# A change to a kernel

A Trainium2 kernel in raw Bass. Each change is traced through the code before it is run; then its result is given, and at the end why.

## The inputs

From the reference program:

~~~python
D_MODEL = 1024
BATCH = 1
SEQ = 2048
DEPTH = 1
N_MIXERS = 2
NORM_EPS = 1e-6
GLA_HEADS = 4
GLA_DK = D_MODEL // 2
GLA_DV = D_MODEL
GLA_DK_HEAD = GLA_DK // GLA_HEADS
GLA_DV_HEAD = GLA_DV // GLA_HEADS
GLA_RANK = 16
GLA_TAU = 16.0
GLA_CHUNK = 64
GLA_IN = 2 * GLA_DK + GLA_DV + GLA_RANK + GLA_DV
DSW_HEADS = 16
DSW_HEAD_DIM = D_MODEL // DSW_HEADS
DSW_WIDTH = DSW_HEADS * DSW_HEAD_DIM
DSW_GROUPS = ((128, 1), (512, 4), (2048, 16))
N_GROUPS = len(DSW_GROUPS)
DSW_IN = N_GROUPS * 3 * DSW_WIDTH + DSW_WIDTH
REL_BUCKETS = 32
REL_MAX_DIST = 2048
D_MIX = D_MODEL
M_HEADS = 4
M_DH = 96
M_W = M_HEADS * M_DH
M_CHUNK = 64
M_CONV = 4
A_HEADS = 6
A_KV = 2
A_DH = 64
A_W = A_HEADS * A_DH
A_KVW = A_KV * A_DH
WINDOW = 128
S_HEADS = 4
S_DH = 64
S_W = S_HEADS * S_DH
S_BLOCK = 128
EPS = 1e-6
SPLITS = (M_W, M_W, M_HEADS, M_HEADS, M_W,
          A_W, A_KVW, A_KVW, A_W,
          S_W, S_W, S_W, S_W)
N_IN = int(sum(SPLITS))
_drawn_inputs = setup_inputs
def setup_inputs(seed=0):
    out = dict(first_inputs(seed))
    for name, value in second_inputs(seed + 1).items():
        if name != "x":
            out[name + "_2"] = value
    return out
def setup_inputs(seed=0):
    import zlib
    import numpy as np
    out = dict(_drawn_inputs(seed))
    spreads = {}
    factors = {'g_post_2': 4.102,
     'm_conv_b_2': 6.072,
     'm_b_i_2': 64.0,
     'm_b_f_2': 24.224,
     'm_norm_g_2': 5.266,
     'm_skip_2': 8.0,
     'a_sinks_2': 25.303}
    for name, (base, spread) in spreads.items():
        noise = np.random.default_rng([zlib.crc32(name.encode()), seed]).standard_normal(out[name].shape)
        drawn = base * np.exp(spread * noise) if base else spread * noise
        out[name] = __import__('jax').numpy.asarray(drawn.astype(out[name].dtype))
    for name, factor in factors.items():
        out[name] = (out[name] * factor).astype(out[name].dtype)
    return out
~~~

## The kernel

This version passes the check below. Parts that the changes do not touch are left out, as marked.

~~~python
from contextlib import ExitStack
import concourse.bass as bass
from concourse import mybir
ALU = mybir.AluOpType
ACT = mybir.ActivationFunctionType
AX = mybir.AxisListType
F32 = mybir.dt.float32
BF16 = mybir.dt.bfloat16
U32 = mybir.dt.uint32
P = 128
S = 2048
D = 1024
T = 128
NT = S // T
KB = D // P
EPS = 1e-6
# ... lines 17 to 20 left out
CH = 64
# ... lines 22 to 24 left out
GA = 32
# ... lines 26 to 28 left out
    def __init__(self, eng, sem, base):
        self.eng, self.sem, self.base, self.n = eng, sem, base, 0
# ... lines 31 to 34 left out
def phase_semaphores(nc, ctx, prefix):
    held = []
    def sem(name):
        held.append(nc.alloc_semaphore(prefix + name))
        return held[-1]
# ... lines 40 to 44 left out
def gla_phase(nc, x, c, ada_w, ada_b, ada_b_cols, norm_g, w_in, w_alpha, b_alpha, norm_h, w_out, final_g, x1,
              w_all, h_hi, h_lo, mod, all_in, w_2, c_2_row, w_mod_t, b_mod_2, g_pre_2, w2_hi, w2_lo):
    with ExitStack() as ctx:
        def sb(name, shape, dt=F32):
            return ctx.enter_context(nc.sbuf_tensor("g_" + name, shape, dt))
        sem = phase_semaphores(nc, ctx, "g_")
# ... lines 51 to 54 left out
        wo_hi, wo_lo = wo_hl[:, 0], wo_hl[:, 1]
# ... lines 56 to 62 left out
        used = [0]
        def carve(n):
            at = used[0]
            used[0] += n
            assert used[0] <= NS * GIN
            return arena[:, at:at + n]
# ... lines 69 to 92 left out
        cols = sb("cols", [P, 200])
# ... lines 94 to 104 left out
        bal_col, eps_col, one_col = cols[:, 64:68], cols[:, 68:69], cols[:, 69:70]
# ... lines 106 to 112 left out
        O, KV = [O0, O1], [KV0, KV1]
# ... lines 114 to 122 left out
        q_in = [sem(f"q_in{n}") for n in range(KB)]
        ring_in = [sem(f"ring_in{n}") for n in range(8)]
        x_in = [sem(f"x_in{n}") for n in range(2)]
# ... lines 126 to 146 left out
        def slot(j):
            return piece[:, j % 2 * W2P:(j % 2 + 1) * W2P]
# ... lines 149 to 160 left out
            def wait(name, v):
                if not (isinstance(v, int) and v <= 0):
                    sp.wait_ge(s[name], v)
# ... lines 164 to 309 left out
            def wait(name, v):
                if not (isinstance(v, int) and v <= 0):
                    act.wait_ge(s[name], v)
# ... lines 313 to 470 left out
            def wait(name, v):
                if not (isinstance(v, int) and v <= 0):
                    dve.wait_ge(s[name], v)
# ... lines 474 to 706 left out
        def _(pe):
            def wait(name, v):
                if not (isinstance(v, int) and v <= 0):
                    pe.wait_ge(s[name], v)
# ... lines 711 to 724 left out
            pe.wait_ge(s["consts_ready"], 1)
# ... lines 726 to 730 left out
            def sum_modulation():
                for n in range(16):
                    pe.wait_ge(s["mod_acc"], KB * (n // 8 + 1))
                    ins = pe.matmul(KV0[:, n:n + 1], acc[:, n * P:(n + 1) * P], ones[:, 0:1], start=(n == 0), stop=(n == 15),
                                    skip_group_check=True)
# ... lines 736 to 769 left out
            def low_rank():
                cs = slice(A0, A0 + GA)
                for half in range(2):
                    for l, r in ((wi_hi, h_hi), (wi_hi, h_lo), (wi_lo, h_hi)):
                        for j in range(4):
                            kb = 4 * half + j
                            ins = pe.matmul(A[j * GA:(j + 1) * GA, 0:T], l[:, kb, cs], r[:, kb, :],
                                            start=(half == 0 and l is wi_hi and r is h_hi), stop=(half == 1 and l is wi_lo),
                                            skip_group_check=True, tile_position=(0, j * GA))
                ins.then_inc(s["glr_done"], 1)
            def tile(i, par, first=False, last=False):
# ... lines 781 to 820 left out
                for h in range(GH):
                    keys, queries = slice(h * T, h * T + CH), slice(h * T + CH, (h + 1) * T)
# ... lines 823 to 862 left out
MH, MD = 4, 96
MW = MH * MD
MB = MW // P
PIECES = [(h, b) for h in range(MH) for b in range(h * MD // P, ((h + 1) * MD - 1) // P + 1)]
TAPS = 4
AH, AKV, AD = 6, 2, 64
AG = AH // AKV
AW = AH * AD
WINDOW = 128
SH, SD = 4, 64
SW = SH * SD
FROW = 32
PARTS = [("i", MH), ("pad", FROW - MH), ("f", MH), ("u", MW), ("mz", MW), ("aq", AW), ("ak", AKV * AD), ("mv", MW),
         ("av", AKV * AD), ("az", AW), ("sq", SW), ("sk", SW), ("sz", SW), ("sv", SW)]
C0 = {n: sum(w for _, w in PARTS[:k]) for k, (n, _) in enumerate(PARTS)}
NIN = sum(w for _, w in PARTS)
W2_GROUPS = (C0["mz"], MW, AW + AKV * AD, MW + AKV * AD, AW, 2 * SW, 2 * SW)
assert sum(W2_GROUPS) == NIN
W2 = NIN + D + FROW - MH
# ... lines 882 to 885 left out
N_SIDE = N_W2 + N_MOD
assert N_SIDE == PER_TILE * (NT - 2)
# ... lines 888 to 894 stand in the diff
        w_hi, w_lo = (w_all[:, n * KB * NIN:(n + 1) * KB * NIN].rearrange("p (k n) -> p k n", k=KB) for n in range(2))
        SIZE = 23800
        arena = sb("arena", [P, SIZE])
        used = [0]
        def carve(n, dt=F32):
            at = used[0]
            used[0] += n if dt == F32 else n // 2
            assert used[0] <= SIZE, used[0]
            v = arena[:, at:used[0]]
            return v if dt == F32 else v.bitcast(dt)
# ... lines 905 to 907 left out
        z_sb, e_sb = [carve(1024) for _ in range(2)], carve(1024)
        u_sb = carve3(MB, T + TAPS - 1)
        cv, ec, cu, skc = (carve3(MB, T) for _ in range(4))
        ct = ec
        va, vw = carve3(MH, MD + 1), carve3(MH, MD + 1)
        qT, kT, k_tok = carve3(MH, T), carve3(MH, T), carve3(MH, MD)
        dx = carve3(MH, T)
        C_st = [carve3(MH, MD + 1) for _ in range(NC)]
        nb, hh = carve3(MH, MD + 1), carve3(MH, MD)
        ym = carve3(MB, T)
        ym_hl = carve(2 * MB * T, BF16).rearrange("p (s b t) -> p s b t", s=2, b=MB)
        q_st = carve(AKV * AG * T, BF16).rearrange("p (g n) -> p g n", g=AKV)
        k_st = carve(2 * AKV * T, BF16).rearrange("p (s g t) -> p s g t", s=2, g=AKV)
        k_lo = carve(2 * AKV * T, BF16).rearrange("p (s g t) -> p s g t", s=2, g=AKV)
        av = carve(AKV * AD)
        av_hl = carve(2 * 3 * AKV * AD, BF16).rearrange("p (v s n) -> p v s n", v=2, s=3)
        sc = carve3(AH, 2 * T)
        ya = carve(AG * T)
        ya_hl = carve(2 * AG * T, BF16).rearrange("p (s n) -> p s n", s=2)
        sqk, sv = carve(2 * SW), carve(SW)
        sqk_hl = carve(4 * SW, BF16).rearrange("p (s n) -> p s n", s=2)
        rows = carve(10 * T)[0:MH, :].rearrange("p (n t) -> p n t", n=10)
# ... lines 930 to 943 left out
        cols = sb("cols", [P, 176])
        at = [0]
# ... lines 946 to 950 left out
        eps_col, one_col, floor_col, ssx, lnx, rsx = (col(1) for _ in range(6))
# ... lines 952 to 968 left out
        sem = phase_semaphores(nc, ctx, "m_")
        s = {n: sem(n) for n in names}
        x_in = [sem(f"x_in{n}") for n in range(2)]
# ... lines 972 to 980 left out
            def wait(name, v):
                if not (isinstance(v, int) and v <= 0):
                    eng.wait_ge(s[name], v)
# ... lines 984 to 988 left out
        def _(sp):
# ... lines 990 to 992 left out
            for n, (h, b) in enumerate(PIECES):
                at, end = max(h * MD, b * P), min((h + 1) * MD, (b + 1) * P)
                for dst, src in ((wq_sb, wq), (wk_sb, wk)):
                    small.append((dst[at - b * P:end - b * P, n, :], src[h, at - h * MD:end - h * MD, :]))
            assert len(small) == SMALL
# ... lines 998 to 1010 stand in the diff
                    sp.dma_start(xs[:, 1 - par, :], x1[(i + 1) * T:(i + 2) * T, :]).then_inc(x_in[1 - par], 16)
                if first:
                    sp.dma_start(gate_d.rearrange("(b p) -> p b", p=P), mod[:, 16:24], allow_slow_non_contiguous=True)\
# ... lines 1014 to 1017 left out
                for g in range(2):
                    ps = slice(g * SD, (g + 1) * SD)
# ... lines 1020 to 1042 stand in the diff
            wait = waiter(pool)
            n_pre = [0]
            def pre(ins):
                n_pre[0] += 1
                ins.then_inc(s["pool_pre"], 1)
                pool.wait_ge(s["pool_pre"], n_pre[0])
# ... lines 1049 to 1055 left out
            pre(pool.affine_select(out=ident[:], in_=ident[:], compare_op=ALU.not_equal, fill=1.0, base=0,
                                   pattern=[[-1, P]], channel_multiplier=1))
# ... lines 1058 to 1060 left out
            pre(pool.affine_select(out=sel_f[:], in_=sel_f[:], compare_op=ALU.not_equal, fill=1.0, base=0,
                                   pattern=[[-1, MH], [0, P]], channel_multiplier=1))
# ... lines 1063 to 1065 left out
            pre(pool.affine_select(out=maskneg[:], in_=maskneg[:], compare_op=ALU.is_ge, fill=MASKED, base=0,
                                   pattern=[[1, T]], channel_multiplier=-1))
            for v in (u_sb, C_st[0], m_0):
                pool.memset(v, 0.0)
            pool.memset(va[:, :, MD:MD + 1], 1.0).then_inc(s["consts_ready"], 1)
            pool.wait_ge(s["consts_ready"], 1)
# ... lines 1072 to 1075 left out
            pre(pool.affine_select(out=bias, in_=bias, compare_op=ALU.is_ge, fill=MASKED, base=WINDOW,
                                   pattern=[[0, AH], [-1, 2 * T]], channel_multiplier=1))
            pool.affine_select(out=bias, in_=bias, compare_op=ALU.is_ge, fill=MASKED, base=-1,
                               pattern=[[0, AH], [1, 2 * T]], channel_multiplier=-1).then_inc(s["bias_ready"], 1)
            pool.wait_ge(s["consts_in"], 16 * SMALL)
# ... lines 1081 to 1087 left out
            def split_ym(i):
                pool.wait_ge(s["ym_done"], i + 1)
                wait("ym_out", 16 * i)
                pool.tensor_tensor(ym_hl[:, 0], ym, wide1(T), ALU.mult).then_inc(s["ym_split"], 1)
                pool.wait_ge(s["ym_split"], 2 * i + 1)
                pool.tensor_tensor(ym_hl[:, 1], ym, ym_hl[:, 0], ALU.subtract).then_inc(s["ym_split"], 1)
            def split_ya(i):
                pool.wait_ge(s["ya_done"], i + 1)
                wait("ya_out", 16 * i)
                pool.tensor_tensor(ya_hl[:, 0], ya, ones[:].broadcast_to([P, AG * T]), ALU.mult).then_inc(s["ya_split"], 1)
                pool.wait_ge(s["ya_split"], 2 * i + 1)
                pool.tensor_tensor(ya_hl[:, 1], ya, ya_hl[:, 0], ALU.subtract).then_inc(s["ya_split"], 1)
            def tile(i, par, half, first, last):
# ... lines 1101 to 1119 left out
                slot = i % 3
# ... lines 1121 to 1123 left out
                pool.tensor_tensor(av_hl[:, 1, slot, :], av, av_hl[:, 0, slot, :], ALU.subtract).then_inc(s["av_lo"], 1)
# ... lines 1125 to 1127 left out
                wait("sq_out", 64 * i)
                wait("sk_out", 64 * i)
                pool.tensor_tensor(sqk_hl[:, 0], sqk, ones[:].broadcast_to([P, 2 * SW]), ALU.mult)\
                    .then_inc(s["sqk_split"], 1)
                pool.wait_ge(s["sqk_split"], 2 * i + 1)
# ... lines 1133 to 1138 stand in the diff
        @block.scalar
        def _(act):
            wait = waiter(act)
            act.preload_act_table_set("natural_log_exp_and_others")
            def x_stats(i, par, half, link):
                act.wait_ge(x_in[par], 16 * (half + par))
# ... lines 1145 to 1167 left out
            def weights(i, first):
                act.wait_ge(s["max_done"], i + 1)
                act.activation(es, es, ACT.Exp)
                for n in range(AH):
                    at = sc[:, n, T if first else 0:2 * T]
                    ins = act.activation(at, at, ACT.Exp, bias=ngm[:, n:n + 1], accum_out=sm[:, n:n + 1])
                ins.then_inc(s["p_done"], 1)
            def tile(i, par, half, first, last):
# ... lines 1176 to 1182 left out
                act.activation(ft, ft, ACT.Ln, bias=one_col[0:MH]).then_inc(s["gate_abs"], 1)
                wait("silu_done", i)
                wait("sz_out", 16 * (i - 1) if not first else 0)
# ... lines 1186 to 1223 left out
                act.activation(sqk[:, 0:SW], G1[:, 0:SW], ACT.Copy, scale=SD ** -0.5).then_inc(s["sqk_copied"], 1)
                act.activation(sqk[:, SW:2 * SW], G1[:, SW:2 * SW], ACT.Copy).then_inc(s["sqk_copied"], 1)
# ... lines 1226 to 1235 left out
                wait("sv_out", 16 * i)
                act.activation(sv, G1[:, 0:SW], ACT.Copy).then_inc(s["sv_copied"], 1)
# ... lines 1238 to 1245 left out
            act.wait_ge(s["consts_ready"], 1)
            all_tiles(tile)
        @block.vector
        def _(dve):
# ... lines 1250 to 1297 left out
            def window_out(i, par):
# ... lines 1299 to 1301 left out
                dve.tensor_tensor(ya, B6[:, 0:AG * T], z_sb[par][:, 384:768], ALU.mult).then_inc(s["ya_done"], 1)
# ... lines 1303 to 1421 left out
        def _(pe):
# ... lines 1423 to 1443 left out
            pe.wait_ge(s["consts_ready"], 1)
# ... lines 1445 to 1465 left out
            def p_times_v(i, first):
# ... lines 1467 to 1470 left out
                for n, (half, v, p) in enumerate(terms):
                    slot = (i if half else i - 1) % 3
                    for g in range(AKV):
                        gs = slice(g * AD, (g + 1) * AD)
                        ins = pe.matmul(B6[gs, 0:AG * T].rearrange("p (j t) -> p j t", j=AG), av_hl[:, v, slot, gs],
                                        pT[:, p, g, :, half, :], start=(n == 0), stop=(n == len(terms) - 1),
                                        skip_group_check=True)
# ... lines 1478 to 1484 left out
            def window_scores(i, par, first):
                for head in range(AH):
                    g, j = head // AG, head % AG
                    ps, js = slice(g * AD, (g + 1) * AD), slice(j * T, (j + 1) * T)
                    for half in range(1 if first else 0, 2):
                        slot = par if half else 1 - par
                        at = (head % 2) * 2 * T + half * T
# ... lines 1492 to 1495 left out
            def tile(i, par, half, first, last):
# ... lines 1497 to 1542 left out
                if first:
                    pe.wait_ge(s["consts_in"], 16 * SMALL)
# ... lines 1545 to 1597 left out
                if not last:
# ... lines 1599 to 1602 left out
            turn_h(NT - 1)
NY = (MW + AW + SW) // P
# ... lines 1605 to 1618 stand in the diff
        zs = [sb(f"zs{n}", [P, 512]) for n in range(NH)]
# ... lines 1620 to 1629 stand in the diff
        y_sb = sb("y_sb", [P, UNITS, 512])
# ... lines 1631 to 1653 stand in the diff
                if v > 0:
                    eng.wait_ge(s[name], v)
            return wait
        COUNT = [UNITS * (n + 1) for n in range(NP2)]
        BASE = [sum(COUNT[:n]) for n in range(NP2 + 1)]
        NU = BASE[NP2]
        LAST = NP2 - 1
# ... lines 1661 to 1673 left out
        at = 0
        for step in range(START, STEPS):
            room = (len(blocks) * (step + 1 - START)) // (STEPS - START) + 1
            n_here = 0
            while at < len(blocks) and at < room + 8 and n_here < 2:
# ... lines 1679 to 1683 left out
                y_at.setdefault(step, []).append(blocks[at])
                at += 1
                n_here += 1
        tail_blocks = blocks[at:]
        def y_end(step):
            return [(n, k) for n, k, b in y_at.get(step, []) if b == (NY if n < LAST else EARLY) - 1]
# ... lines 1690 to 1722 stand in the diff
                    sp.dma_start(xr[n % 2][:, tt, :], x1[rows, :]).then_inc(s["x_in"], 16)
            def store(n):
                for tt in range(2):
                    rows = slice((2 * n + tt) * T, (2 * n + tt + 1) * T)
                    if n < LAST:
                        sp.wait_ge(s["y_used"], 4 * n + 2 * (tt + 1))
# ... lines 1729 to 1757 stand in the diff
                    sp.wait_ge(s["x_out"], 32 * (n - 2))
                    load_x(n - 1)
            for n in range(NP2 - 3, NP2):
                store(n)
                if n == NP2 - 3:
                    sp.wait_ge(s["x_out"], 32 * (n + 1))
                    load_x(NP2 - 1)
            sp.wait_ge(s["x_out"], 32 * NP2)
# ... lines 1766 to 1788 stand in the diff
                pool.wait_ge(s["y_scaled"], 4 * n + 2 * tt + h + 1)
                pool.tensor_tensor(xr[n % 2][:, tt, half], xr[n % 2][:, tt, half], y_sb[:, 2 * tt + h, :], ALU.add)\
                    .then_inc(s["y_used"], 1)
            for step in range(STEPS + 6):
                g, k = step - SOFT, (step - SOFT) % UNITS
                if 0 <= g < NU:
                    pool.wait_ge(s["sp_done"], g + 1)
                    wait("cs_done", g - NH + 3)
                    pool.tensor_tensor(hi[g % NH][:], sp_[k], one_col.broadcast_to([P, 512]), ALU.mult).then_inc(s["hi_done"], 1)
# ... lines 1798 to 1800 left out
                            y_add(n, k // 2, h)
        @block.scalar
# ... lines 1803 to 1809 stand in the diff
                if unit(g)[3]:
                    act.wait_ge(s["z_read"], g + 1)
                    act.activation(ab[k], zs[g % NH][:], ACT.Abs).then_inc(s["abs_done"], 1)
                else:
                    act.wait_ge(s["z_done"], g + 1)
                    act.activation(ab[k], Z[g % NZ][:], ACT.Abs).then_inc(s["abs_done"], 1)
# ... lines 1816 to 1818 left out
                act.activation(ab[k], ab[k], ACT.Ln, bias=one_col).then_inc(s["ln_done"], 1)
# ... lines 1820 to 1823 left out
            def ys_high(n):
                act.wait_ge(s["ys_done"], n + 1)
                wait("y_done", UNITS * (n - SIDES + 1))
                act.activation(ys_hi[n % SIDES][:].rearrange("p b t -> p (b t)"), ys, ACT.Copy).then_inc(s["ys_hi_done"], 1)
# ... lines 1828 to 1868 left out
            for k in range(UNITS):
                y_square(LAST, k)
# ... lines 1871 to 1877 stand in the diff
            def heads2(v):
                return v.rearrange("p (h t) -> p h t", h=2)
            def z_copy(g):
                n, u, k, diagonal, pair = unit(g)
                wait("arg_done", g - NH + 1)
                dve.wait_ge(s["z_done" if diagonal else "abs_done"], g + 1)
# ... lines 1884 to 1889 left out
            def softplus(g):
# ... lines 1891 to 1894 left out
                dve.scalar_tensor_tensor(sp_[k], zs[g % NH][:], 0.0, ab[k], ALU.max, ALU.add).then_inc(s["sp_done"], 1)
            def low(g):
                dve.wait_ge(s["hi_done"], g + 1)
                dve.tensor_tensor(lo[g % NH][:], sp_[g % UNITS], hi[g % NH][:], ALU.subtract).then_inc(s["lo_done"], 1)
            def exponent(g):
                k = g % UNITS
                dve.wait_ge(s["cs_done"], g + 1)
                wait("av_done", g - 3)
                dve.tensor_tensor(ar[k][:], zs[g % NH][:], C[k % 2][:], ALU.subtract).then_inc(s["arg_done"], 1)
# ... lines 1904 to 1912 stand in the diff
                dve.wait_ge(s["ys_hi_done"], n + 1)
                dve.tensor_tensor(ys_lo[side][:].rearrange("p b t -> p (b t)"), ys,
                                  ys_hi[side][:].rearrange("p b t -> p (b t)"), ALU.subtract).then_inc(s["ys_lo_done"], 1)
# ... lines 1916 to 1920 left out
            def y_scale(n, tt, halves=(0, 1)):
                dve.wait_ge(s["row_done"], 1)
                dve.wait_ge(s["y_stat"], 2 * n + tt + 1)
                for h in halves:
                    half = slice(h * 512, (h + 1) * 512)
                    yt = y_sb[:, 2 * tt + h, :]
                    dve.scalar_tensor_tensor(yt, yt, rsy[:, tt:tt + 1], gp_row[:, half], ALU.mult, ALU.mult)\
                       .then_inc(s["y_scaled"], 1)
                    if n == LAST:
                        dve.wait_ge(s["x_in"], 32 * (n + 1))
                        dve.wait_ge(s["y_scaled"], 4 * n + 2 * tt + h + 1)
                        dve.tensor_tensor(xr[n % 2][:, tt, half], xr[n % 2][:, tt, half], yt, ALU.add).then_inc(s["y_last"], 1)
            for step in range(STEPS):
                if 0 <= step - SUMS < NU:
                    exponent(step - SUMS)
# ... lines 1936 to 1964 left out
            for tt in range(2):
                y_scale(LAST, tt)
# ... lines 1967 to 1977 stand in the diff
                wait("abs_done", g - NZ + 1)
                for j in range(2):
# ... lines 1980 to 1986 stand in the diff
                n, u, k, diagonal, pair = unit(g)
                bank = C[k % 2]
                pe.wait_ge(s["lo_done"], g + 1)
                wait("arg_done", g - 1)
# ... lines 1991 to 2000 stand in the diff
                if u == 0:
                    wait("ys_done", n)
                if u == 0 and n < 5:
                    pe.wait_ge(v_in[n], 16)
# ... lines 2005 to 2011 left out
            def y_product(n, k, b, first, last):
                side, tt, h = n % SIDES, k // 2, k % 2
                ts, cs = slice(tt * T, (tt + 1) * T), slice(h * 512, (h + 1) * 512)
# ... lines 2015 to 2021 left out
                else:
                    y_hi, y_lo = (v[side][:, b - EARLY, ts] for v in (ys_hi, ys_lo))
                pe.matmul(bank[:], y_hi, wo_hi[:, b, cs], start=first, stop=False)
                pe.matmul(bank[:], y_hi, wo_lo[:, b, cs], start=False, stop=False)
                ins = pe.matmul(bank[:], y_lo, wo_hi[:, b, cs], start=False, stop=last)
                if last:
                    ins.then_inc(s["y_done"], 1)
# ... lines 2029 to 2037 stand in the diff
                y_product(n, k, b, b == 0, b == (NY if n < LAST else EARLY) - 1)
# ... lines 2039 to 2057 left out
def build(nc, a, out):
    def dram(name, shape, dt=F32):
        return nc.dram_tensor(name, shape, dt, kind="Internal").ap()
    x1 = dram("x1", [S, D])
    ym_d, ya_d = dram("ym_d", [NT * P, 2 * MB * T], BF16), dram("ya_d", [NT * P, 2 * AG * T], BF16)
    sq_d, sk_d = dram("sq_d", [NT * SD, 2 * SH * T], BF16), dram("sk_d", [NT * P, SH * T], BF16)
    sv_d, sz_d = dram("sv_d", [S, SW]), dram("sz_d", [S, SW])
    w2_hi, w2_lo, gate_d = dram("w2_hi", [D, W2], BF16), dram("w2_lo", [D, W2], BF16), dram("gate_d", [D])
    with ExitStack() as ctx:
        w_all = ctx.enter_context(nc.sbuf_tensor("w_all", [P, 2 * KB * NIN], BF16))
        h_hi = ctx.enter_context(nc.sbuf_tensor("h_hi", [P, KB, T], BF16))
        h_lo = ctx.enter_context(nc.sbuf_tensor("h_lo", [P, KB, T], BF16))
        mod = ctx.enter_context(nc.sbuf_tensor("mod", [P, 3 * KB], F32))
        sem = phase_semaphores(nc, ctx, "x_")
        all_in = [sem(f"all_in{n}") for n in range(len(W2_GROUPS))]
        gla_phase(nc, a["x"], a["c_cols"], a["ada_w"], a["ada_b"], a["ada_b_cols"], a["norm_g_cols"], a["gla_w_in"],
# ... lines 2074 to 2083 stand in the diff
         ('b_mod_2', 0, 3 * D, P), ('g_pre_2', 0, D, P), ('m_conv_w_2', 0, TAPS * MW, P),
         ('m_conv_b_2', 0, MW, P), ('m_norm_g_2', 0, MW, P), ('m_skip_2', 0, MW, P), ('m_b_i_2', 0, MH, MH),
         ('m_b_f_2', 0, MH, MH)]
_OUTS = [((1, S, D), 'float32')]
def _w_in_2_columns():
    import numpy as _np
    order = [("u", MW), ("mv", MW), ("i", MH), ("f", MH), ("mz", MW), ("aq", AW), ("ak", AKV * AD), ("av", AKV * AD),
             ("az", AW), ("sq", SW), ("sk", SW), ("sv", SW), ("sz", SW)]
    at, lies = 0, {}
# ... lines 2093 to 2112 left out
    for name, lo, hi, width in _COLS:
# ... lines 2114 to 2128 left out
~~~

## The check

Each version is built for the chip and then run in the instruction-level simulator with its race detector on. The run must end, and the outputs must be finite and agree with the reference within bounds. A version can fail by a data race, a semaphore race, a deadlock, NaN or inf, wrong values, a read of memory that it has not written, or a refusal by the build. The simulator fills memory that was never written with NaN and refuses most reads of bytes that still belong to an earlier tile.

## Change 1, to the kernel above

~~~diff
--- before.py
+++ after.py
@@ -888,7 +888,7 @@
 MASKED = -1e30
 SLOPES = [2.0 ** (-8.0 * (h + 1) / AH) for h in range(AH)]
 def mix_phase(nc, x1, w_all, h_hi, h_lo, mod, all_in, g_pre, conv_w, conv_b, wq, wk, b_i, b_f, norm_h, skip, sinks,
-              ym_d, ya_d, sq_d, sk_d, sv_d, sz_d, gate_d):
+              ym_d, ya_d, sq_d, sk_d, sv_d, sz_d, gate_d, stick):
     with ExitStack() as ctx:
         def sb(name, shape, dt=F32):
             return ctx.enter_context(nc.sbuf_tensor("m_" + name, shape, dt))
@@ -998,13 +998,16 @@
             sp.wait_ge(s["w_zeroed"], 2)
             for dst, src in small:
                 sp.dma_start(dst, src).then_inc(s["consts_in"], 16)
+            def out_of(i, name):
+                return stick.late_out if i == NT - 1 else s[name]
             def store_ym(i):
                 wait("ym_split", 2 * (i + 1))
                 sp.dma_start(ym_d[bass.ds(i * P, P), :], ym_hl.rearrange("p s h t -> p (s h t)"))\
-                  .then_inc(s["ym_out"], 16)
+                  .then_inc(out_of(i, "ym_out"), 16)
             def store_ya(i):
                 wait("ya_split", 2 * (i + 1))
-                sp.dma_start(ya_d[bass.ds(i * P, P), :], ya_hl.rearrange("p s n -> p (s n)")).then_inc(s["ya_out"], 16)
+                sp.dma_start(ya_d[bass.ds(i * P, P), :], ya_hl.rearrange("p s n -> p (s n)"))\
+                  .then_inc(out_of(i, "ya_out"), 16)
             def tile(i, par, half, first, last):
                 if not last:
                     wait("xn_done", i)
@@ -1020,23 +1023,37 @@
                     for v in range(2):
                         dst = sq_d[bass.ds(i * SD, SD), :].rearrange("r (v b g t) -> r v b g t", v=2, b=2, g=2)
                         sp.dma_start(dst[:, v, :, g, :], sqk_hl[ps, v, 0:SW].rearrange("p (b t) -> p b t", b=2))\
-                          .then_inc(s["sq_out"], 16)
+                          .then_inc(out_of(i, "sq_out"), 16)
                         dst = sk_d[bass.ds(i * P + v * SD, SD), :].rearrange("r (b g t) -> r b g t", b=2, g=2)
                         sp.dma_start(dst[:, :, g, :], sqk_hl[ps, v, SW:2 * SW].rearrange("p (b t) -> p b t", b=2))\
-                          .then_inc(s["sk_out"], 16)
+                          .then_inc(out_of(i, "sk_out"), 16)
                 if not first:
                     store_ya(i - 1)
                 wait("sv_copied", i + 1)
-                sp.dma_start(sv_d[bass.ds(i * P, P), :], sv).then_inc(s["sv_out"], 16)
+                sp.dma_start(sv_d[bass.ds(i * P, P), :], sv).then_inc(out_of(i, "sv_out"), 16)
+                if last:
+                    load_front()
                 wait("silu_done", i + 1)
-                sp.dma_start(sz_d[bass.ds(i * P, P), :], z_sb[par][:, 768:1024]).then_inc(s["sz_out"], 16)
+                sp.dma_start(sz_d[bass.ds(i * P, P), :], z_sb[par][:, 768:1024]).then_inc(out_of(i, "sz_out"), 16)
+            def load_front():
+                for n in ("ym_out", "ya_out", "sv_out", "sz_out"):
+                    sp.wait_ge(s[n], 16 * (NT - 1))
+                for n in ("sq_out", "sk_out"):
+                    sp.wait_ge(s[n], 64 * (NT - 1))
+                stick.load_k(sp, 0)
+                stick.load_q(sp, 0)
             all_tiles(tile)
+            stick.load_k(sp, 1)
+            stick.load_q(sp, 1)
+            stick.load_v(sp, 0)
+            stick.load_yz(sp, 0)
             store_ya(NT - 1)
+            stick.load_wo(sp)
+            stick.load_v(sp, 1)
+            stick.load_k(sp, 2)
+            stick.load_q(sp, 2)
             store_ym(NT - 1)
-            for n in ("ym_out", "ya_out", "sv_out", "sz_out"):
-                sp.wait_ge(s[n], 16 * NT)
-            for n in ("sq_out", "sk_out"):
-                sp.wait_ge(s[n], 64 * NT)
+            stick.load_v(sp, 2)
             sp.wait_ge(s["gate_out"], 16)
         @block.gpsimd
         def _(pool):
@@ -1133,6 +1150,19 @@
                 pool.tensor_tensor(sqk_hl[:, 1], sqk, sqk_hl[:, 0], ALU.subtract).then_inc(s["sqk_split"], 1)
                 pool.wait_ge(s["silu_rec"], i + 1)
                 pool.tensor_tensor(z_sb[par], z_sb[par], e_sb, ALU.mult).then_inc(s["silu_done"], 1)
+                if i == 1:
+                    stick_consts()
+            def stick_consts():
+                pre(pool.memset(stick.eps_col, EPS))
+                pre(pool.memset(stick.one_col, 1.0))
+                for m, op, b, sign in ((stick.tri, ALU.is_ge, 0, 1), (stick.unt, ALU.is_gt, 0, -1)):
+                    pre(pool.memset(m, 1.0))
+                    pre(pool.affine_select(out=m, in_=m, compare_op=op, fill=0.0, base=b, pattern=[[-sign, P]],
+                                           channel_multiplier=sign))
+                for n in range(2):
+                    pre(pool.memset(stick.cap[:, n], -MASKED))
+                    pre(pool.affine_select(out=stick.cap[:, n], in_=stick.cap[:, n], compare_op=ALU.is_gt, fill=MASKED,
+                                           base=-T * (1 - n), pattern=[[1, 2 * T]], channel_multiplier=-1))
             all_tiles(tile)
             split_ya(NT - 1)
             split_ym(NT - 1)
@@ -1605,14 +1635,80 @@
 T2 = 2 * T
 NP2 = S // T2
 UNITS = 4
-def stick_phase(nc, x1, g_post, w2_hi, w2_lo, gate_d, ym_d, ya_d, sq_d, sk_d, sv_d, sz_d, out):
+SIDES, Q_SIDES = 4, 3
+LATE = 4 * 2 + 4
+class StickInputs:
+    def __init__(self, nc, ctx, sem, w_all, w2_hi, w2_lo, ym_d, ya_d, sq_d, sk_d, sv_d, sz_d):
+        self.w2_hi, self.w2_lo, self.ym_d, self.ya_d, self.sq_d, self.sz_d = w2_hi, w2_lo, ym_d, ya_d, sq_d, sz_d
+        self.k_blocks, self.v_blocks = (d.rearrange("(n p) f -> p n f", p=P) for d in (sk_d, sv_d))
+        used = [0]
+        def carve(n, dt=BF16):
+            at = used[0]
+            used[0] += n if dt == BF16 else 2 * n
+            assert used[0] <= 2 * KB * NIN
+            v = w_all[:, at:used[0]]
+            return v if dt == BF16 else v.bitcast(dt)
+        def slot(at):
+            return (at(2 * T2, F32).rearrange("p (b t) -> p b t", b=2),
+                    at(4 * MB * T).rearrange("p (a v b t) -> p a v b t", a=2, v=2, b=MB),
+                    at(4 * AW).rearrange("p (a v b t) -> p a v b t", a=2, v=2, b=AW // P))
+        self.k_c = carve(NT * SH * T).rearrange("p (n f) -> p n f", n=NT)
+        self.v_c = carve(NT * SW, F32).rearrange("p (n f) -> p n f", n=NT)
+        self.q = [carve(2 * SH * T2).rearrange("p (v h t) -> p v h t", v=2, h=SH) for _ in range(Q_SIDES)]
+        self.wo_hi, self.wo_lo = (carve(NY * D).rearrange("p (k d) -> p k d", k=NY) for _ in range(2))
+        self.yz = [slot(carve) for _ in range(SIDES - 1)]
+        self.new_slot = slot
+        def sb(name, shape, dt=F32):
+            return ctx.enter_context(nc.sbuf_tensor("b_" + name, shape, dt))[:]
+        self.tri, self.unt = sb("tri", [P, P], BF16), sb("unt", [P, P], BF16)
+        self.cap = sb("cap", [P, 2, T2])
+        cols = sb("cols", [P, 2])
+        self.eps_col, self.one_col = cols[:, 0:1], cols[:, 1:2]
+        self.late_out, self.wo_in = sem("late_out"), sem("wo_in")
+        self.k_in = [sem(f"k_in{n}") for n in range(5)]
+        self.v_in = [sem(f"v_in{n}") for n in range(5)]
+        self.q_in = [sem(f"q_in{side}") for side in range(Q_SIDES)]
+        self.yz_in = [sem(f"yz_in{side}") for side in range(SIDES)]
+    def load_k(self, sp, n):
+        a, b = 2 * n, 2 * n + 2 if n < 4 else NT
+        sp.dma_start(self.k_c[:, a:b], self.k_blocks[:, a:b]).then_inc(self.k_in[n], 16)
+    def load_v(self, sp, n):
+        a, b = 2 * n, 2 * n + 2 if n < 4 else NT
+        sp.dma_start(self.v_c[:, a:b], self.v_blocks[:, a:b]).then_inc(self.v_in[n], 16)
+    def load_q(self, sp, n):
+        side = n % Q_SIDES
+        src = self.sq_d[2 * n * SD:(2 * n + 2) * SD, :].rearrange("(a r) (c t) -> r c a t", a=2, t=T)
+        for half in range(2):
+            dst = self.q[side][half * SD:(half + 1) * SD].rearrange("p v h (a t) -> p (v h) a t", a=2)
+            for a in range(2):
+                sp.dma_start(dst[:, :, a], src[:, :, a]).then_inc(self.q_in[side], 16)
+    def load_yz(self, sp, n):
+        side = n % SIDES
+        rows = slice(2 * n * P, (2 * n + 2) * P)
+        sz, ym, ya = self.yz[side]
+        for tt in range(2):
+            sp.dma_start(sz[:, :, tt * T:(tt + 1) * T], self.sz_d[(2 * n + tt) * P:(2 * n + tt + 1) * P, :].rearrange("p (b t) -> p b t", b=2))\
+              .then_inc(self.yz_in[side], 16)
+        for dst, src in ((ym, self.ym_d), (ya, self.ya_d)):
+            sp.dma_start(dst.rearrange("p a v b t -> p a (v b t)"), src[rows, :].rearrange("(a p) f -> p a f", a=2))\
+              .then_inc(self.yz_in[side], 16)
+    def load_wo(self, sp):
+        for dst, src in ((self.wo_hi, self.w2_hi), (self.wo_lo, self.w2_lo)):
+            sp.dma_start(dst, src[:, NIN:NIN + D].rearrange("(k p) n -> p k n", p=P)).then_inc(self.wo_in, 16)
+def stick_phase(nc, x1, g_post, gate_d, stick, out):
     with ExitStack() as ctx:
         def sb(name, shape, dt=F32):
             return ctx.enter_context(nc.sbuf_tensor("s_" + name, shape, dt))
-        SIDES = 4
-        wo_hi, wo_lo = sb("wo_hi", [P, NY, D], BF16), sb("wo_lo", [P, NY, D], BF16)
-        k_c = sb("k_c", [P, NT, SH * T], BF16)
-        v_c = sb("v_c", [P, NT, SW])
+        wo_hi, wo_lo, k_c, v_c, q_sb = stick.wo_hi, stick.wo_lo, stick.k_c, stick.v_c, stick.q
+        yz_4 = sb("yz_4", [P, 4 * T2 + 4 * MB * T + 4 * AW], BF16)[:]
+        yz_used = [0]
+        def carve_4(n, dt=BF16):
+            at = yz_used[0]
+            yz_used[0] += n if dt == BF16 else 2 * n
+            v = yz_4[:, at:yz_used[0]]
+            return v if dt == BF16 else v.bitcast(dt)
+        stick.yz.append(stick.new_slot(carve_4))
+        sz_sb, ym_sb, ya_sb = ([slot[n] for slot in stick.yz] for n in range(3))
         ab = [sb(f"ab{n}", [P, 512])[:] for n in range(UNITS)]
         sp_ = [sb(f"sp{n}", [P, 512])[:] for n in range(UNITS)]
         NH = 6
@@ -1620,10 +1716,6 @@
         ar = [sb(f"ar{n}", [P, 512]) for n in range(UNITS)]
         hi = [sb(f"hi{n}", [P, 512], BF16) for n in range(NH)]
         lo = [sb(f"lo{n}", [P, 512], BF16) for n in range(NH)]
-        q_sb = [sb(f"q{n}", [P, 2, SH, T2], BF16) for n in range(2)]
-        sz_sb = [sb(f"sz{n}", [P, 2, T2]) for n in range(SIDES)]
-        ym_sb = [sb(f"ym{n}", [P, 2, 2, MB, T], BF16) for n in range(SIDES)]
-        ya_sb = [sb(f"ya{n}", [P, 2, 2, AW // P, T], BF16) for n in range(SIDES)]
         ys = sb("ys", [P, 512])[:]
         ys_hi, ys_lo = ([sb(f"ys_{v}{n}", [P, 2, T2], BF16) for n in range(SIDES)] for v in ("hi", "lo"))
         xr = [sb(f"xr{n}", [P, 2, D]) for n in range(2)]
@@ -1631,23 +1723,18 @@
         y_part = sb("y_part", [P, UNITS, 512])
         junk = sb("junk", [P, 512], BF16)
         gp_row, g_row = sb("gp_row", [P, D]), sb("g_row", [P, D])
-        tri, unt = sb("tri", [P, P], BF16), sb("unt", [P, P], BF16)
-        cap = sb("cap", [P, 2, T2])
+        tri, unt, cap, eps_col, one_col = stick.tri, stick.unt, stick.cap, stick.eps_col, stick.one_col
         cols = sb("cols", [P, 64])
-        eps_col, one_col = cols[:, 24:25], cols[:, 25:26]
         ssy, sst, lny, rsy = cols[:, 26:30], cols[:, 30:32], cols[:, 32:34], cols[:, 34:36]
         banks = [ctx.enter_context(nc.psum_tensor(f"s_bank{b}", [P, 512], F32)) for b in range(8)]
         NZ = 3
         Z, C, O, M = banks[0:3], banks[3:5], banks[5], banks[6:8]
-        names = ("consts_in pool_pre consts_ready wo_in row_done x_in x_out "
+        names = ("consts_in row_done x_in x_out "
                  "z_done z_read abs_done abs_exp ln_done sp_done hi_done lo_done cs_done arg_done a_done av_done "
                  "ys_done ys_hi_done ys_lo_done y_done y_read part_read y_sq y_stat_mid y_stat y_scaled y_used y_last").split()
         sem = phase_semaphores(nc, ctx, "s_")
         s = {n: sem(n) for n in names}
-        k_in = [sem(f"k_in{n}") for n in range(5)]
-        v_in = [sem(f"v_in{n}") for n in range(5)]
-        q_in = [sem(f"q_in{side}") for side in range(2)]
-        yz_in = [sem(f"yz_in{side}") for side in range(SIDES)]
+        k_in, v_in, q_in, yz_in, wo_in = stick.k_in, stick.v_in, stick.q_in, stick.yz_in, stick.wo_in
         block = ctx.enter_context(nc.Block())
         def waiter(eng):
             def wait(name, v):
@@ -1690,33 +1777,12 @@
         @block.sync
         def _(sp):
             wait = waiter(sp)
-            k_blocks, v_blocks = (d.rearrange("(n p) f -> p n f", p=P) for d in (sk_d, sv_d))
-            def load_k(n):
-                a, b = 2 * n, 2 * n + 2 if n < 4 else NT
-                sp.dma_start(k_c[:, a:b], k_blocks[:, a:b]).then_inc(k_in[n], 16)
-            def load_v(n):
-                a, b = 2 * n, 2 * n + 2 if n < 4 else NT
-                sp.dma_start(v_c[:, a:b], v_blocks[:, a:b]).then_inc(v_in[n], 16)
             def load_q(n):
-                side = n % 2
-                wait("z_done", BASE[n - 1] if n >= 2 else 0)
-                for tt in range(2):
-                    ts = slice(tt * T, (tt + 1) * T)
-                    for half in range(2):
-                        sp.dma_start(q_sb[side][half * SD:(half + 1) * SD, :, :, ts].rearrange("p v h t -> p (v h) t"),
-                                     sq_d[(2 * n + tt) * SD:(2 * n + tt + 1) * SD, :].rearrange("r (n t) -> r n t", t=T))\
-                          .then_inc(q_in[side], 16)
+                wait("z_done", BASE[n - Q_SIDES + 1] if n >= Q_SIDES else 0)
+                stick.load_q(sp, n)
             def load_yz(n):
-                side = n % SIDES
                 wait("y_done", UNITS * (n - SIDES + 1))
-                for tt in range(2):
-                    ts = slice(tt * T, (tt + 1) * T)
-                    rows = slice((2 * n + tt) * P, (2 * n + tt + 1) * P)
-                    sp.dma_start(sz_sb[side][:, :, ts], sz_d[rows, :].rearrange("p (b t) -> p b t", b=2))\
-                      .then_inc(yz_in[side], 16)
-                    sp.dma_start(ym_sb[side][:, tt].rearrange("p s b t -> p (s b t)"), ym_d[rows, :]).then_inc(yz_in[side], 16)
-                    sp.dma_start(ya_sb[side][:, tt].rearrange("p s h t -> p (s h t)"), ya_d[rows, :])\
-                      .then_inc(yz_in[side], 16)
+                stick.load_yz(sp, n)
             def load_x(n):
                 for tt in range(2):
                     rows = slice((2 * n + tt) * T, (2 * n + tt + 1) * T)
@@ -1729,29 +1795,20 @@
                     else:
                         sp.wait_ge(s["y_last"], 2 * (tt + 1))
                     sp.dma_start(out[rows, :], xr[n % 2][:, tt, :]).then_inc(s["x_out"], 16)
-            load_k(0)
-            load_q(0)
-            load_k(1)
-            load_q(1)
-            for n in range(2):
-                load_v(n)
-            load_k(2)
-            load_v(2)
-            load_yz(0)
-            load_k(3)
-            for dst, src in ((wo_hi, w2_hi), (wo_lo, w2_lo)):
-                sp.dma_start(dst[:], src[:, NIN:NIN + D].rearrange("(k p) n -> p k n", p=P)).then_inc(s["wo_in"], 16)
-            load_v(3)
             load_yz(1)
-            load_k(4)
-            load_v(4)
+            stick.load_k(sp, 3)
+            stick.load_v(sp, 3)
+            sp.wait_ge(stick.late_out, 16 * LATE)
+            stick.load_k(sp, 4)
+            stick.load_v(sp, 4)
             for dst, src in ((g_row[:], gate_d), (gp_row[:], g_post[0])):
                 sp.dma_start(dst, src.partition_broadcast(P)).then_inc(s["consts_in"], 16)
             load_x(0)
             load_x(1)
             for n in range(1, NP2):
+                if n + 2 < NP2:
+                    load_q(n + 2)
                 if n + 1 < NP2:
-                    load_q(n + 1)
                     load_yz(n + 1)
                 if n >= 3:
                     store(n - 3)
@@ -1766,23 +1823,6 @@
         @block.gpsimd
         def _(pool):
             wait = waiter(pool)
-            n_pre = [0]
-            def pre(ins):
-                n_pre[0] += 1
-                ins.then_inc(s["pool_pre"], 1)
-                pool.wait_ge(s["pool_pre"], n_pre[0])
-            pre(pool.memset(eps_col, EPS))
-            pre(pool.memset(one_col, 1.0))
-            for m, op, b in ((tri, ALU.is_ge, 0), (unt, ALU.is_gt, 0)):
-                pre(pool.memset(m[:], 1.0))
-                sign = 1 if m is tri else -1
-                pre(pool.affine_select(out=m[:], in_=m[:], compare_op=op, fill=0.0, base=b, pattern=[[-sign, P]],
-                                       channel_multiplier=sign))
-            for n in range(2):
-                pre(pool.memset(cap[:, n], -MASKED))
-                pre(pool.affine_select(out=cap[:, n], in_=cap[:, n], compare_op=ALU.is_gt, fill=MASKED,
-                                       base=-T * (1 - n), pattern=[[1, T2]], channel_multiplier=-1))
-            pool.memset(cols[:, 42:43], 0.0).then_inc(s["consts_ready"], 1)
             def y_add(n, tt, h):
                 half = slice(h * 512, (h + 1) * 512)
                 pool.wait_ge(s["x_in"], 32 * (n + 1))
@@ -1803,7 +1843,6 @@
         def _(act):
             wait = waiter(act)
             act.preload_act_table_set("natural_log_exp_and_others")
-            act.wait_ge(s["consts_ready"], 1)
             def z_abs_exp_ln(g):
                 k = g % UNITS
                 wait("sp_done", g - 3)
@@ -1871,7 +1910,6 @@
         @block.vector
         def _(dve):
             wait = waiter(dve)
-            dve.wait_ge(s["consts_ready"], 1)
             def rows():
                 dve.wait_ge(s["consts_in"], 32)
                 dve.tensor_tensor(gp_row[:], gp_row[:], g_row[:], ALU.mult).then_inc(s["row_done"], 1)
@@ -1904,9 +1942,9 @@
             def gate(n):
                 side = n % SIDES
                 dve.wait_ge(s["av_done"], BASE[n + 1])
-                dve.wait_ge(yz_in[side], 96 * (n // SIDES + 1))
+                dve.wait_ge(yz_in[side], 64 * (n // SIDES + 1))
                 wait("ys_lo_done", n)
-                dve.tensor_tensor(ys, O[:], sz_sb[side][:].rearrange("p b t -> p (b t)"), ALU.mult)\
+                dve.tensor_tensor(ys, O[:], sz_sb[side].rearrange("p b t -> p (b t)"), ALU.mult)\
                    .then_inc(s["ys_done"], 1)
             def ys_low(n):
                 side = n % SIDES
@@ -1967,11 +2005,10 @@
         @block.tensor
         def _(pe):
             wait = waiter(pe)
-            pe.wait_ge(s["consts_ready"], 1)
             def scores(g):
                 n, u, k, diagonal, pair = unit(g)
                 if u == 0:
-                    pe.wait_ge(q_in[n % 2], 64 * (n // 2 + 1))
+                    pe.wait_ge(q_in[n % Q_SIDES], 64 * (n // Q_SIDES + 1))
                     if n < 5:
                         pe.wait_ge(k_in[n], 16)
                 wait("z_read", g - NZ + 1)
@@ -1980,7 +2017,7 @@
                     h = 2 * (k % 2) + j
                     keys = k_c[:, 2 * pair + (1 - k // 2), h * T:(h + 1) * T]
                     for v in range(2):
-                        ins = pe.matmul(Z[g % NZ][:, j * T2:(j + 1) * T2], keys, q_sb[n % 2][:, v, h, :],
+                        ins = pe.matmul(Z[g % NZ][:, j * T2:(j + 1) * T2], keys, q_sb[n % Q_SIDES][:, v, h, :],
                                         start=(v == 0), stop=(v == 1))
                 ins.then_inc(s["z_done"], 1)
             def sums(g):
@@ -1991,10 +2028,10 @@
                 start = diagonal and k < 2
                 if not start:
                     pk = (g - 2) % NH
-                    pe.matmul(bank[:], unt[:], hi[pk][:], start=False, stop=False, skip_group_check=True)
-                    pe.matmul(bank[:], unt[:], lo[pk][:], start=False, stop=False, skip_group_check=True)
-                pe.matmul(bank[:], tri[:], hi[g % NH][:], start=start, stop=False, skip_group_check=True)
-                pe.matmul(bank[:], tri[:], lo[g % NH][:], start=False, stop=True, skip_group_check=True)\
+                    pe.matmul(bank[:], unt, hi[pk][:], start=False, stop=False, skip_group_check=True)
+                    pe.matmul(bank[:], unt, lo[pk][:], start=False, stop=False, skip_group_check=True)
+                pe.matmul(bank[:], tri, hi[g % NH][:], start=start, stop=False, skip_group_check=True)
+                pe.matmul(bank[:], tri, lo[g % NH][:], start=False, stop=True, skip_group_check=True)\
                   .then_inc(s["cs_done"], 1)
             def values(g):
                 n, u, k, diagonal, pair = unit(g)
@@ -2029,9 +2066,9 @@
             def y_early(n, k, b):
                 if b == 0:
                     if n == 0 and k == 0:
-                        pe.wait_ge(s["wo_in"], 32)
+                        pe.wait_ge(wo_in, 32)
                     if k == 0:
-                        pe.wait_ge(yz_in[n % SIDES], 96 * (n // SIDES + 1))
+                        pe.wait_ge(yz_in[n % SIDES], 64 * (n // SIDES + 1))
                     done = UNITS * n + k - 1
                     wait("y_read", min(done, UNITS * LAST))
                     wait("part_read", done - UNITS * LAST)
@@ -2074,10 +2111,11 @@
                   a["gla_w_alpha"], a["gla_b_alpha_cols"], a["gla_norm_g"], a["gla_w_out"], a["final_g"], x1,
                   w_all, h_hi, h_lo, mod, all_in, a["w_2"], a["c_2"][0], a["w_mod_2_t"], a["b_mod_2_cols"], a["g_pre_2_cols"],
                   w2_hi, w2_lo)
+        stick = StickInputs(nc, ctx, sem, w_all, w2_hi, w2_lo, ym_d, ya_d, sq_d, sk_d, sv_d, sz_d)
         mix_phase(nc, x1, w_all, h_hi, h_lo, mod, all_in, a["g_pre_2_cols"], a["m_conv_w_2_cols"],
                   a["m_conv_b_2_cols"], a["m_wq_2"][0], a["m_wk_2"][0], a["m_b_i_2_cols"], a["m_b_f_2_cols"],
-                  a["m_norm_g_2_cols"], a["m_skip_2_cols"], a["a_sinks_2"][0], ym_d, ya_d, sq_d, sk_d, sv_d, sz_d, gate_d)
-    stick_phase(nc, x1, a["g_post_2"], w2_hi, w2_lo, gate_d, ym_d, ya_d, sq_d, sk_d, sv_d, sz_d, out[0])
+                  a["m_norm_g_2_cols"], a["m_skip_2_cols"], a["a_sinks_2"][0], ym_d, ya_d, sq_d, sk_d, sv_d, sz_d, gate_d, stick)
+        stick_phase(nc, x1, a["g_post_2"], gate_d, stick, out[0])
 _INS = ['x', 'ada_w', 'ada_b', 'gla_norm_g', 'gla_w_out', 'final_g',
         'c_2', 'g_post_2', 'm_wq_2', 'm_wk_2', 'a_sinks_2']
 _COLS = [('c', 0, D, P), ('ada_b', 0, 2 * D, P), ('norm_g', 0, D, P), ('gla_b_alpha', 0, GH * GDK, P),
~~~

### Trace

1. The diff, hunk by hunk.
 - `mix_phase` gains the parameter `stick`.
 - Sync queue of the mix phase: the last tile's stores increment `stick.late_out`. `load_front` and later calls load k, q, v, yz and wo into views of `w_all`. The final waits on the six store semaphores go.
 - Pool queue of the mix phase: at `i == 1`, `stick_consts` fills eps, one, `tri`, `unt`, `cap`.
 - New class `StickInputs`: views of `w_all`, tensors `b_tri`, `b_unt`, `b_cap`, `b_cols`, and semaphores `late_out`, `wo_in`, `k_in`, `v_in`, `q_in` (3), `yz_in` (4).
 - `stick_phase`: its own wo, k, v, q, sz, ym, ya tensors go. `yz_4` is added. `consts_ready` and `pool_pre` go.
 - Stick sync queue: the first loads are shortened, q uses three sides, `load_q(n + 2)`.
 - yz counts go from 96 to 64, and q indices from `% 2` to `% Q_SIDES`.
 - `build`: `stick_phase` moves inside the `with` that holds `w_all`, `h_hi`, `h_lo`, `mod`.

2. Do the views fit `w_all`? `NIN` = 36 + 5·384 + 2·128 + 4·256 = 3236, so `w_all` holds 2·8·3236 = 51776 bf16, or 103552 bytes per partition. The carve in bf16 elements: `k_c` 16·512 = 8192; `v_c` 16·256·2 = 8192; q 3·2048 = 6144; wo 2·8·1024 = 16384; a yz slot 1024 + 1536 + 1536 = 4096, three of them 12288. The total is 51200, below 51776. The assert holds.

3. Do the counts of `late_out` agree? In the last tile sq stores 2·2 = 4 times and sk 4 times; sv, sz, ya and ym once each. That is 12 DMAs, and `LATE = 4 * 2 + 4` = 12. The wait is `16 * LATE` = 192, the full sum, so no partial completion can meet it. The mix phase's own semaphores stop at 16·15 and 64·15, exactly what `load_front` asks. Among the printed lines, `store_ya(i - 1)` with i = 15 precedes `load_front`; the call that stores ym 14 is in left-out lines.

4. Could an early load read a DRAM row not yet landed? The loads before the `late_out` wait cover k, v blocks 0 to 7, q 0 to 2 (tiles 0 to 5) and yz 0 and 1 (tiles 0 to 3). The full counts of `load_front` cover tiles 0 to 14. `load_k(4)`, `load_v(4)` and all later q and yz follow `sp.wait_ge(stick.late_out, 16 * LATE)`. This closes.

5. Do the q sides keep their contents long enough? `load_q(3)` overwrites side 0 and waits `z_done` for `BASE[3 - 3 + 1]` = `BASE[1]` = 4, all score units of n = 0. `load_q(7)` overwrites side 1, whose last reader is n = 4, and waits `BASE[5]`. Each load has 2·2 = 4 DMAs, 64 in all; the reader waits `64 * (n // 3 + 1)`: 64 for n = 0, 128 for n = 3, 192 for n = 7. The next load of a side follows PE's completion of the old group, itself behind the earlier q count, so two loads do not mix in one count.

6. Do the yz sides agree? A load is two sz, one ym and one ya DMA: 4·16 = 64. Both waits were changed to `64 * (n // SIDES + 1)`. Reuse waits `UNITS * (n - SIDES + 1)` of `y_done`: n = 4 waits 4, after side 0 was used. The reshape of ym, `p a v b t -> p a (v b t)`, gives 768 elements per tile, equal to a row of `ym_d`.

7. Are `w_all` bytes overwritten while PE still reads weights? `load_front` follows `wait("sv_copied", i + 1)` for i = 15. ACT copies sv from `G1[:, 0:SW]`, which follows that projection's matmuls; matmuls complete in program order. Whether any weight matmul stands after the sv projection is in left-out PE lines, so this stays open and no fault is shown. `load_wo` likewise relies on gla's stores of `w2_hi`, left out.

8. Constants: each instruction of `stick_consts` goes through `pre`, which waits for its own completion. Operands are SBUF, legal for GpSimd. The stick phase's engines start after the mix block; the removed `consts_ready` waits go with the writes moved earlier. Whether `i == 1` is a plain integer test rests on the left-out `all_tiles`; `slot = i % 3` used as an index points to unrolled tiles.

9. Does the stick phase still fit SBUF? `build` now runs it while the outer tensors are live, and all its `sb` lines are printed. Bytes per partition:
 - outer: `w_all` 103552, `h_hi` and `h_lo` 2·2048 = 4096, `mod` 96: 107744.
 - `b_tri`, `b_unt` 512, `b_cap` 2048, `b_cols` 8: 110312.
 - `yz_4` 4096 bf16 = 8192: 118504.
 - `ab`, `sp_` 8·2048 = 16384: 134888.
 - `zs` 6·2048 = 12288: 147176.
 - `ar` 4·2048 = 8192: 155368.
 - `hi`, `lo` 12·1024 = 12288: 167656.
 - `ys` 2048: 169704. `ys_hi`, `ys_lo` 8·1024 = 8192: 177896.
 - `xr` 2·8192 = 16384: 194280.
 - `y_sb`, `y_part` 16384: 210664.
 - `junk` 1024: 211688. `gp_row`, `g_row` 8192: 219880.
 - `cols` 256: 220136.

10. The limit: the Trainium skill's "SBUF — State Buffer" gives 224 KiB active on trn2, less 16 KiB of DMA-descriptor scratch, about 208 KiB = 212992 bytes. The new total is 7144 bytes above it.

11. Cross-check against the earlier version: wo 32768, k 16384, v 16384, q 8192, sz 8192, ym 12288, ya 12288, and the unchanged tensors with masks and `cols` 104192, gives 210688. That fits with 2304 bytes to spare. The difference to 220136 is 9448: the third q side 4096, `h_hi` and `h_lo` 4096, `mod` 96, unused tail of `w_all` 1152, and `b_cols` 8. The two sums agree.

12. The mix phase grows by only 2568 bytes; its known part is `w_all`, h, `mod`, arena 95200 and `cols` 704, or 203648, making 206216 with the new tensors. Its other tensors are left out, so that total cannot be formed.

13. Weighing: the semaphore counts, q and yz rotation and DRAM ordering close. The overlay of weights rests on unseen PE order. The space total of `stick_phase` follows from printed lines alone and exceeds the usable size on every schedule, at allocation, before anything runs. The remaining doubt is whether this build reserves the full 16 KiB scratch, since 220136 lies below the raw 229376. The forecast is a refusal for lack of SBUF, around the allocation of `gp_row` and `g_row`.

Verdict before the run: the build refuses it (chance of passing: 27 in 100).

### Result

The version read memory that it had not written, or went out of bounds.

~~~text
RuntimeError: Attempt to read data for sbuf tensor m_arena (id: 34) accessed memory that's potentially conflicting with
  - s_hi0 (line 1701, 
~~~

## Trying a fix

The message, cut after "(line 1701,", says that a read of m_arena touches bytes that now belong to s_hi0; line 1701 is the `return ctx.enter_context(...)` of `sb` in `stick_phase`. `mix_phase` frees its arena on return, and `stick_phase` allocates over it. The last tile's stores still read arena views: `sqk_hl`, `sv`, `z_sb`, `ya_hl`, `ym_hl`. The change moved their counts to `late_out` and removed the mix queue's closing waits. The only wait for 192 now stands in the stick sync queue, which does not hold back Pool's write of `hi[0]`. The last stores, queued among loads, are likely the readers; the cut hides which. The repair can finish all 12 stores before the mix block ends. Waiting after `stick.load_v(sp, 2)` protects every overlaid tensor at once and keeps the early loads.

~~~diff
--- before.py
+++ after.py
@@ -1055,4 +1055,5 @@
             store_ym(NT - 1)
             stick.load_v(sp, 2)
+            sp.wait_ge(stick.late_out, 16 * LATE)
             sp.wait_ge(s["gate_out"], 16)
         @block.gpsimd
~~~

The 4 sq, 4 sk and four single stores are all issued before the new wait, so 16 · 12 = 192 is reached without deadlock. The block cannot end while a store reads the arena. The loads issued before it write only `w_all`, which stays allocated, and the later wait is redundant. No space is added. The remaining risk is a hidden fault in the weight overlay or a reused load side, which rests partly on left-out lines. Chance of passing: 87 in 100.

The patched version failed with a semaphore race.

~~~text
SemaphoreRace: Pool (I-26508) waits for semaphore $128 s_x_in >= 32, which can be met by SP (I-26338) (incremented it to 16), SP (I-26339) (incremented it to 32) and also by SP (I-26340) (incremented it to 48), SP (I-26341) (incremented it to 64): on hardware the wait may pass after either.
~~~

### A second try, on top of the first

The m_arena conflict is gone; another fault that it hid now shows. `load_x(0)` and `load_x(1)` issue four DMAs back to back on one semaphore: I-26338 and I-26339 bring `x_in` to 32, I-26340 and I-26341 to 64. Pool waits for 32 in `y_add(0, ...)`. Engines finish independently, so increments of the second pair can fill that count while a row of `xr[0]` is missing. Before, `load_q(2)` was issued behind these loads. Likely its completion, seen through `q_in` and the scores of n = 2, told Pool beforehand that they had landed; the change moved it into the mix phase. Waiting for 32 between the loads supplies the order directly. Later x loads already follow a full `x_out` wait, with those stores behind earlier loads. Two semaphores would touch more waits, perhaps left-out ones.

~~~diff
--- before.py
+++ after.py
@@ -1806,4 +1806,5 @@
                 sp.dma_start(dst, src.partition_broadcast(P)).then_inc(s["consts_in"], 16)
             load_x(0)
+            sp.wait_ge(s["x_in"], 32)
             load_x(1)
             for n in range(1, NP2):
~~~

Only `load_x(0)` has incremented `x_in` when SP waits, so 32 means both of its DMAs landed. The increments to 48 and 64 then come after the counted ones, and Pool's wait is safe. `load_x(0)` depends on no stick engine, so no deadlock arises; no space or semaphore is added. A third fault is possible where another wait leaned on the moved loads, though the q, yz, `consts_in` and `wo_in` counts close. Chance of passing: 84 in 100.

The patched version passed the check.

The passing run confirms that both waits together satisfy the check; the patched version was not run on a chip. Both faults are cured, not merely hidden. The first wait gives up the overlap of the last stores with the stick phase; the second holds `load_x(1)` and everything behind it in the sync queue. The later `late_out` wait could now go. Try 1 says the closing waits were removed, but `sp.wait_ge(s["gate_out"], 16)` stayed. That `load_q(2)` once told Pool of the landings is a guess that rests on left-out lines.

## Why change 1 failed

An engine may write over the source bytes of a DMA only when that write is ordered after the DMA has read them; for a write by a compute engine, waiting for the DMA's full completion count, or for something ordered after that count, gives this order. The Trainium skill's "DMA: Bandwidth & Descriptors" gives that count as the sign that a DMA is done. Before the change, the closing waits on the six store semaphores protected the sources; after it, no wait in the mix block covered all of the last tile's twelve stores.

For the second fault, if the waiter has not already been told that the counted increments have landed, an uncounted DMA increment that it has not been told of is safe only when it is ordered after the wait or after the counted increments. Without a wait between their issues, nothing orders the increments of two DMAs of the sync queue across engines.

A chip could be harmed (not run): Pool writes `hi[0]` after `sp_done`, and nothing printed ties that to the last stores in the unpatched change. Whether the bytes are lost depends on timing.

The trace in hindsight. The sums of steps 3 and 4 hold, but they ask only half the question. They counted the stores and checked which DRAM rows the early loads read, then closed. No step asked who owns the SBUF source of the last stores once the mix phase returns, though step 1 had noted that the final waits go.

Step 13 is false as a verdict. The sum of 220136 bytes stands, and the patched version adds no tensor, yet it was built and passed. The limit of about 208 KiB that step 10 takes from the skill page did not decide this build, and the 229376 bytes active are not exceeded. Step 13 raised that doubt itself and then set it aside.

Step 13 also says that the semaphore counts close. The steps followed the counts of the stores, q and yz, but none looked at `x_in`, on lines that the change leaves alone, nor asked what order the moved `load_q(2)` might have given it.

To carry over. When a change moves a store's completion wait past the end of the scope that holds its source tensor, check that the source bytes stay allocated and unwritten until that wait, and not only that the stored rows are awaited before they are read. When it moves a load, check also which unchanged waits may have leaned on that load's completion.
